# A change to a kernel

A Trainium2 kernel in raw Bass. Each change is traced through the code before it is run; then its result is given, and at the end why.

## The inputs

From the reference program:

~~~python
D_MODEL = 1024
BATCH = 1
SEQ = 512
DEPTH = 1
MLA_HEADS = 8
MLA_NOPE = 64
MLA_ROPE = 32
MLA_QK = MLA_NOPE + MLA_ROPE
MLA_V = 64
Q_LORA = 256
KV_LORA = 128
ROPE_THETA = 10000.0
Q_BLOCK = 128
RWKV_HEADS = 8
RWKV_HEAD = 64
RWKV_WIDTH = RWKV_HEADS * RWKV_HEAD
DECAY_LORA = 64
AAA_LORA = 64
GATE_LORA = 128
RWKV_SLAB = 3 * RWKV_WIDTH + DECAY_LORA + AAA_LORA + GATE_LORA
GN_EPS = 64e-5
IN_SIZES = (Q_LORA, KV_LORA, MLA_ROPE, RWKV_SLAB, D_MODEL, D_MODEL)
D_IN = sum(IN_SIZES)
N_EXPERTS = 32
TOP_K = 4
D_FF = D_MODEL
SWIGLU_LIMIT = 7.0
SWIGLU_ALPHA = 1.702
EXPERT_BLOCK = 128
NORM_EPS = 1e-6
kernel_name = 'hybrid_mla_rwkv7_moe_adaln'
~~~

The reference program's inputs, by name, type and shape:

~~~text
x: float32 [1, 512, 1024]
c: float32 [1, 1024]
positions: int32 [1, 512]
ada_w: float32 [1, 1024, 6144]
ada_b: float32 [1, 6144]
norm_mix_w: float32 [1, 1024]
norm_ffn_w: float32 [1, 1024]
w_in: float32 [1, 1024, 4256]
q_a_norm_w: float32 [1, 256]
w_q_up: float32 [1, 256, 768]
kv_a_norm_w: float32 [1, 128]
w_kv_up: float32 [1, 128, 1024]
q_norm_w: float32 [1, 96]
k_norm_w: float32 [1, 96]
w_o_mla: float32 [1, 512, 1024]
rwkv_mu: float32 [1, 1792]
rwkv_w0: float32 [1, 512]
rwkv_w2: float32 [1, 64, 512]
rwkv_a0: float32 [1, 512]
rwkv_a2: float32 [1, 64, 512]
rwkv_g2: float32 [1, 128, 512]
rwkv_k_k: float32 [1, 512]
rwkv_k_a: float32 [1, 512]
rwkv_r_k: float32 [1, 8, 64]
rwkv_ln_w: float32 [1, 512]
rwkv_ln_b: float32 [1, 512]
rwkv_w_o: float32 [1, 512, 1024]
w_out: float32 [1, 1024, 1024]
w_router: float32 [1, 1024, 32]
b_router: float32 [1, 32]
w_gate_up: float32 [1, 32, 1024, 2048]
b_gate_up: float32 [1, 32, 2048]
w_down: float32 [1, 32, 1024, 1024]
b_down: float32 [1, 32, 1024]
~~~

## The kernel

This version passes the check below. Parts that the changes do not touch are left out, as marked.

~~~python
import math
from contextlib import ExitStack
import concourse.bass as bass
from concourse import mybir
F32 = mybir.dt.float32
F32R = mybir.dt.float32r
I32 = mybir.dt.int32
U32 = mybir.dt.uint32
ALU = mybir.AluOpType
ACT = mybir.ActivationFunctionType
AX_X = mybir.AxisListType.X
P = 128
SEQ, D = 512, 1024
NT, KD = SEQ // P, D // P
# ... lines 15 to 19 left out
FT = WIDTH // P
# ... lines 21 to 34 left out
RING = 3
MIN_JOBS, MAX_JOBS = SEQ * TOP_K // P, (SEQ * TOP_K + N_EXP * (P - 1)) // P
ROWS = {}
# ... lines 38 to 40 left out
    ROWS[_name] = (_n, _k)
    _n += _k
N_ROWS = _n
class Steps:
    def __init__(self, sem, names):
        self.sem, self.value, self.count = sem, {n: i + 1 for i, n in enumerate(names)}, 0
# ... lines 47 to 51 left out
    def at(self, name):
        return self.sem, self.value[name]
def names(fmt, n):
    return [fmt.format(i) for i in range(n)]
class Space:
    def __init__(self, nc, ctx, a):
        self.nc, self.ctx, self.a = nc, ctx, a
    def sb(self, ctx, **shapes):
        return [ctx.enter_context(self.nc.sbuf_tensor(f"sb_{name}", shape, dt)) for name, (shape, dt) in shapes.items()]
    def sem(self, ctx, name):
        return ctx.enter_context(self.nc.semaphore(name))
    def steps(self, ctx, name, order):
# ... lines 64 to 74 stand in the diff
    chunks += [rows(a["w_o_mla"], 0, D), rows(a["rwkv_w_o"], 0, D)]
# ... lines 76 to 82 stand in the diff
def load_chunk(g, eng, i):
    eng.dma_start(slot(g, i), g.chunks[i]).then_inc(g.ring_in[i % RING], 16)
# ... lines 85 to 111 stand in the diff
            for name, (at, k) in ROWS.items():
                src = flat.get(name)
                if src is None:
# ... lines 115 to 138 stand in the diff
        @block.scalar
# ... lines 140 to 148 stand in the diff
            small(g.freq[:, :], a["inv_freq"].partition_broadcast(P).rearrange("p a n -> p (a n)"))
            sc.dma_start(g.pos[:, :], a["positions"][0].rearrange("(t p) -> p t", p=P), allow_slow_non_contiguous=True).then_inc(g.small_in, 16)
            small(g.w_lo[0:64, :], a["rwkv_w2"][0])
# ... lines 152 to 154 left out
            sc.wait_ge(*vec.at("cols"))
            sc.activation(g.sig[:, :], g.cols[:, 0:KD], ACT.Sigmoid).then_inc(*act("sig"))
            sc.wait_ge(x_in, 16)
            for t in range(NT):
                if t:
                    sc.wait_ge(*act.at(f"sq{t - 1}"))
                sc.activation(unused, g.x[:, t, :], ACT.Square, accum_out=g.ss[:, t:t + 1]).then_inc(*act(f"sq{t}"))
# ... lines 162 to 175 stand in the diff
            ve.memset(g.eps[:, 1:2], GN_EPS).then_inc(g.eps_ready, 1)
            ve.memset(g.ada_b_rows[:, :, :], 0.0).then_inc(*vec("rows"))
            ve.wait_ge(*pe.at("rows"))
            ve.tensor_copy(g.cols[:, :], ps[0][:, 0:N_ROWS]).then_inc(*vec("cols"))
            ve.wait_ge(*act.at("sig"))
            ve.wait_ge(*vec.at("cols"))
            ve.tensor_tensor(g.cond[:, :], g.cols[:, 0:KD], g.sig[:, :], ALU.mult).then_inc(*vec("cond"))
            ve.wait_ge(*pool_s.at("c2"))
# ... lines 184 to 257 stand in the diff
        ins.then_inc(*s(f"c{s.count}"))
        pool.wait_ge(s.sem, s.count)
    def select(dst, pattern, op, fill, base, cm):
# ... lines 261 to 270 left out
        for at in (slice(0, 64), slice(64, P)):
# ... lines 272 to 300 left out
    for dst, n, cm in ((g.iota_row, P, 0), (g.iota_part, 1, 1)):
# ... lines 302 to 304 left out
def phase_project(nc, g):
    with ExitStack() as ctx:
# ... lines 307 to 314 left out
        outs = ["l0", "l1"] + [f"r{i}" for i in f4] + [f"k{i}" for i in f4] + [f"{x}{i}" for i in f4 for x in ("zw", "za")]
        outs += [f"{x}{i}" for x in ("g", "ss", "v", "m", "bo") for i in f4]
        pe = g.steps(ctx, "b_pe", outs)
        exps = [[f"{x}{i}" for x in ("ew", "ep", "ei")] for i in f4]
        act = g.steps(ctx, "b_act", outs[:6] + ["tanh", "sigg"] + outs[6:18] + names("sq{}", 4) + outs[18:26] + exps[0] + exps[1]
                      + ["v0", "v1"] + exps[2] + ["v2", "v3"] + exps[3] + names("m{}", 4))
# ... lines 321 to 323 left out
        vec = g.steps(ctx, "b_vec", ["not_mu", "zero"] + [x for n in lerps[:10] for x in (f"t_{n}", n)] + names("kk0{}", 4)
                      + [x for i in f4 for x in forms(i) + ({1: ["t_v0", "v0", "t_v1", "v1"], 2: ["t_v2", "v2", "t_v3", "v3"]}.get(i, []))]
                      + names("bv{}", 4))
        block = ctx.enter_context(nc.Block())
        bank = {n: g.ps[j % 8] for j, n in enumerate(outs)}
        @block.sync
        def _(sp):
            for i, last in ((LO, "l1"), (LO + 1, "r3"), (LO + 2, "k3"), (LO + 3, "v3"), (MLA, "m3")):
                if i + RING <= MLA:
                    sp.wait_ge(*pe.at(last))
                    load_chunk(g, sp, i + RING)
# ... lines 335 to 343 left out
            def feature(name, chunk, i):
                te.wait_ge(*chunk_loaded(g, chunk))
                w = slot(g, chunk)
                product(name, [(w[:, k, P * i:P * i + P], g.hT[:, k, :]) for k in range(KD)])
# ... lines 348 to 420 left out
        def _(ve):
# ... lines 422 to 425 left out
            def shift(name, dst, mu):
# ... lines 427 to 436 left out
            for i in f4:
                shift(f"k{i}", g.Kt[:, i, :], 4 + i)
# ... lines 439 to 445 stand in the diff
                        shift(f"v{n}", g.v[:, n, :], 8 + n)
                j = i % 2
# ... lines 448 to 451 left out
                ve.tensor_tensor_scan(csum[:, j, :], g.chunk_mask[:, :], sw[:, i, :], 0.0, ALU.mult, ALU.add).then_inc(*vec(f"L{i}"))
# ... lines 453 to 481 left out
def phase_rwkv(nc, g):
    with ExitStack() as ctx:
        fts, pair = range(FT), range(2)
# ... lines 485 to 489 left out
        (g.tok, g.square) = g.sb(ctx, tok=([P, 2, NT, 4, P], F32), square=([P, 2, SEQ], F32))
# ... lines 491 to 497 left out
        T = [by_unit(g.Kt[:, f, :]) for f in fts]
        TT = [by_unit(g.Bt[:, f, :]) for f in fts]
# ... lines 500 to 505 stand in the diff
            for f in fts:
                order += [f"tt{f}{l}"] + ([f"t{f}{l}"] if l < 5 else [f"x0{f}"])
# ... lines 508 to 515 left out
        act_names, vec_names = [], []
        for n in order:
# ... lines 518 to 524 left out
            elif k == "ry":
                vec_names += [f"r{f}{c}" for c in pair]
                act_names += [f"y0_{f}{c}" for c in pair]
            elif k == "eg":
# ... lines 529 to 535 stand in the diff
        vec_names += ["rs"] + [f"{x}{f}" for f in fts for x in ("yn", "ya")]
        act_names += [f"ysq{f}" for f in fts] + ["std"]
        act = g.steps(ctx, "c_act", act_names)
        vec = g.steps(ctx, "c_vec", vec_names)
        block = ctx.enter_context(nc.Block())
        ps = g.ps
        def bank(f, i):
            return ps[f + 4 * i]
        def rows(hh):
            return slice(64 * hh, 64 * hh + 64)
# ... lines 546 to 548 left out
            return slice(P * t + 64 * c, P * t + 64 * c + 64)
        def by_chunk(ap, c):
# ... lines 551 to 556 stand in the diff
                for u in range(UNITS):
                    for c in pair:
                        mm = te.matmul(out[rows(c), 64 * u:64 * u + 64], lhsT[rows(c), u, :], rhs[rows(c), u, :], start=True, stop=True)
                return mm
            for r in pair:
                for f in fts:
                    if r:
                        te.wait_ge(*vec.at(f"gm{f}{r - 1}1"))
# ... lines 565 to 573 left out
            for t in range(NT):
                for f in fts:
                    te.wait_ge(*(act.at(f"tm{f}{t - 2}") if t >= 2 else vec.at(f"gm{f}1{t}")))
                    cols = slice(P * t, P * t + P)
# ... lines 578 to 668 left out
        def _(po):
            def masked(l, f):
                mask = g.level_mask[:, l:l + 1, :].broadcast_to([P, UNITS, 64])
                po.tensor_tensor(off[f][l % 2], gm_all[:, f, :, 0, :], mask, ALU.mult).then_inc(*pool(f"off{f}{l}"))
            for f in fts:
                po.wait_ge(*vec.at(f"gm{f}11"))
                masked(0, f)
                masked(1, f)
            for f in fts:
                po.wait_ge(*pe.at(f"tm{f}3"))
                po.wait_ge(*pool.at(f"off{f}0"))
                eye = g.eye64[:, :].unsqueeze(1).broadcast_to([P, UNITS, 64])
                po.tensor_tensor(TT[f], off[f][0], eye, ALU.add).then_inc(*pool(f"i{f}"))
            for l in range(2, 6):
                for f in fts:
                    po.wait_ge(*(pool.at(f"i{f}") if l == 2 else pe.at(f"xx{f}{l - 2}")))
                    masked(l, f)
            for f in fts:
                po.wait_ge(*vec.at(f"ya{f}"))
                po.tensor_tensor(g.yT[:, f, :], yc_of(f), g.gate[:, f, :], ALU.mult).then_inc(*pool(f"yT{f}"))
        @block.scalar
        def _(sc):
# ... lines 691 to 704 left out
            for f in fts:
                sc.wait_ge(*pe.at(f"y1{f}"))
                for hh in pair:
                    sc.copy(g.x[:, f, 512 * hh:512 * hh + 512], bank(f, hh)[:, :]).then_inc(*act(f"y1{f}{hh}"))
            for f in fts:
                for c in pair:
# ... lines 711 to 716 stand in the diff
                    sc.wait_ge(g.squares_used, f - 1)
                sc.activation(ysq[:, f % 2, :], yc_of(f), ACT.Square).then_inc(*act(f"ysq{f}"))
            sc.wait_ge(*pe.at("var"))
# ... lines 720 to 725 stand in the diff
                    ve.wait_ge(*pe.at(f"gm{f}{r}"))
                    for hh in pair:
# ... lines 728 to 745 stand in the diff
                    src = bank(f, c)[:, :].rearrange("p (t x n) -> p t x n", t=NT, x=2)
                    eye = g.eye64[:, :].unsqueeze(1).broadcast_to([P, NT, 64])
                    w = g.w_end[:, f, :].rearrange("p (t c) -> p t c", t=NT)[:, :, c:c + 1].broadcast_to([P, NT, 64])
                    ve.tensor_tensor(by_chunk(g.Bt[:, f, :], c), src[:, :, 0, :], eye, ALU.add).then_inc(*vec(f"e{f}{c}"))
                    ve.tensor_tensor(by_chunk(g.Kt[:, f, :], c), src[:, :, 1, :], w, ALU.mult).then_inc(*vec(f"g{f}{c}"))
            ve.wait_ge(*pe.at(f"eg{FT - 1}"))
            ve.memset(g.AR[:, :, 0, 0, 0:64], 0.0).then_inc(*vec("s_first"))
            for c in range(NCH - 1):
                for f in fts:
                    ve.wait_ge(*pe.at(f"s{c}_{f}"))
                    at = c + 1
                    dst = g.AR[:, f, at // 2, 0, 64 * (at % 2):64 * (at % 2) + 64]
# ... lines 758 to 776 left out
def phase_mla(nc, g):
    with ExitStack() as ctx:
        (g.w_q, g.w_kv, g.cn, g.cT, g.qk, g.sqk, g.rope, g.v_tok, g.probT, g.o_tok, g.ss2, g.ssn, g.stat, g.trig, g.ang, g.turns,
         g.posf, g.junk2) = g.sb(ctx, w_q=([P, 2, HEADS * QK], F32), w_kv=([P, HEADS * (NOPE + DV)], F32), cn=([P, NT, Q_LORA + KV_LORA], F32),
             cT=([P, 3, SEQ], F32), qk=([P, 2, 2 * HEADS, QK], F32), sqk=([P, 2 * HEADS, QK], F32), rope=([P, 2, 4, 2 * HEADS, HALF], F32),
             v_tok=([P, NT, HEADS * DV], F32), probT=([P, 2, SEQ], F32), o_tok=([P, NT, HEADS * DV], F32),
             ss2=([P, NT, 2], F32), ssn=([P, NT, 2 * HEADS], F32), stat=([P, 4, NT * HEADS], F32), trig=([P, 2, NT, HALF], F32),
# ... lines 784 to 790 stand in the diff
        act = g.steps(ctx, "d_act", [f"{x}{t}" for t in ts for x in ("sqq", "sqk")] + ["stq", "stk"] + names("ct{}", 3) + ["sin"]
                      + [n for t in ts for n in [f"{x}{t}" for x in ("q0_", "q1_", "kn0_", "vv0_", "kn1_", "vv1_", "kr", "sq", "sn")]
# ... lines 793 to 805 stand in the diff
        for u in units:
            pe_names += ([f"s{u + 2}"] if u + 2 < len(units) else []) + [f"pt{u}"] + ([f"o{u - 1}"] if u else [])
        pe_names += [f"o{len(units) - 1}"] + names("ot{}", 4)
        pe = g.steps(ctx, "d_pe", pe_names)
        block = ctx.enter_context(nc.Block())
        ps = g.ps
# ... lines 812 to 821 stand in the diff
                te.wait_ge(*vec.at("ck3" if j == 2 else "cq3"))
# ... lines 823 to 828 stand in the diff
                    if t:
# ... lines 830 to 891 left out
        def _(po):
            for t in ts:
                po.wait_ge(*vec.at(f"nq{t}"))
                x = g.qk[:, t % 2, :, :].rearrange("p (a h) n -> p a h n", a=2)
                for i in range(1):
                    w = g.qk_w[:, :, :].unsqueeze(2).broadcast_to([P, 2, HEADS, QK])
                    po.tensor_tensor(x, x, w, ALU.mult).then_inc(*pool(f"nw{t}"))
        @block.scalar
        def _(sc):
# ... lines 901 to 906 left out
            for i, n, k in ((0, "stq", Q_LORA), (1, "stk", KV_LORA)):
                sc.activation(g.ss2[:, :, i], g.ss2[:, :, i], ACT.Sqrt, bias=g.eps[:, 0:1], scale=1.0 / k).then_inc(*act(n))
            for j in range(3):
                sc.wait_ge(*pe.at(f"ct{j}"))
                w = g.col("q_a_norm_w", j) if j < 2 else g.col("kv_a_norm_w")
                sc.activation(g.cT[:, j, :], ps[j][:, :], ACT.Copy, scale=w).then_inc(*act(f"ct{j}"))
# ... lines 913 to 918 stand in the diff
                    sc.copy(dst, ps[4 + j][0:QK, :].rearrange("p (h n) -> p h n", h=4)).then_inc(*act(f"tq{t}{j}"))
# ... lines 920 to 960 left out
        def _(ve):
# ... lines 962 to 972 left out
            ve.tensor_scalar(g.turns[:, 0, :, :], g.ang[:, :, :], 1.0 / TWO_PI, 0.25, ALU.mult, ALU.add).then_inc(*vec("n0"))
            ve.tensor_scalar(g.turns[:, 1, :, :], g.ang[:, :, :], 1.0 / TWO_PI, None, ALU.mult).then_inc(*vec("n1"))
            ve.wait_ge(*vec.at("n1"))
            ve.tensor_scalar(g.turns[:, :, :, :], g.turns[:, :, :, :], ROUND, None, ALU.add).then_inc(*vec("n2"))
            ve.wait_ge(*vec.at("n2"))
            ve.tensor_scalar(g.turns[:, :, :, :], g.turns[:, :, :, :], -ROUND, None, ALU.add).then_inc(*vec("n3"))
            ve.wait_ge(*vec.at("n3"))
            for j in range(2):
                rest = g.ang[:, :, :]
                for i, part in enumerate(TURN_PARTS):
                    dst = g.trig[:, j, :, :]
                    ve.scalar_tensor_tensor(dst, g.turns[:, j, :, :], -part, rest, ALU.mult, ALU.add).then_inc(*vec(f"r{j}{i}"))
                    ve.wait_ge(*vec.at(f"r{j}{i}"))
                    rest = dst
            ve.tensor_scalar(g.trig[:, 0, :, :], g.trig[:, 0, :, :], TWO_PI / 4, None, ALU.add).then_inc(*vec("shift"))
            ve.wait_ge(*vec.at("shift"))
# ... lines 989 to 994 stand in the diff
                ve.tensor_reduce(g.ssn[:, t, :], g.sqk[:, :, :], AX_X, ALU.add).then_inc(*vec(f"red{t}"))
# ... lines 996 to 1030 left out
def phase_output(nc, g):
    with ExitStack() as ctx:
# ... lines 1033 to 1036 left out
        ks, ts = range(KD), range(NT)
        rows_in = g.sem(ctx, "rows_back")
# ... lines 1039 to 1048 left out
        vec = g.steps(ctx, "e_vec", names("hT{}", 2) + names("ob{}", 4) + ["p0"] + names("ob{}", 8)[4:] + ["p1"]
                      + [x for i in range(4) for x in (f"ga{2 * i}", f"ga{2 * i + 1}", f"p{i + 2}")] + both + names("s{}", 8) + evens)
        block = ctx.enter_context(nc.Block())
# ... lines 1052 to 1054 left out
        def _(sp):
            for i, s, last in ((OA, pe, "oa7"), (OB, pe, "ob7"), (GA, vec, "p1"), (GA + 1, vec, "p3"), (GB, vec, "p5")):
                sp.wait_ge(*s.at(last))
                load_chunk(g, sp, i + RING)
            sp.wait_ge(*vec.at("s7"))
            sp.dma_start(g.x[:, :, :], g.a["x"][0].rearrange("(t p) d -> p t d", p=P)).then_inc(rows_in, 16)
            sp.wait_ge(g.mod_out, 16)
            sp.dma_start(g.mod[:, :, :], g.mod_rows.partition_broadcast(P).rearrange("p a r n -> p (a r) n")).then_inc(rows_in, 16)
# ... lines 1063 to 1188 left out
        self.sem, self.place, self.n, self.done = sem, {s: i + 1 for i, s in enumerate(order)}, len(order), 0
# ... lines 1190 to 1196 left out
    def at(self, name, turn):
        return self.sem, self.n * turn + (self.n + self.place[name])
    def before(self, name, turn):
        return self.sem, self.n * turn + self.place[name]
N_POS, RAW, PARTS = 12, 6, 4
# ... lines 1202 to 1211 left out
    src = w[0][bass.ds(e, 1), 512 * half:512 * half + 512, 512 * n:512 * n + 512]
# ... lines 1213 to 1227 left out
        rows = g.route_rows[:, :]
# ... lines 1229 to 1238 left out
        ss, rstd = rows[:, 2720:2724], rows[:, 2724:2728]
# ... lines 1240 to 1245 left out
        square = g.mod[:, 0, :]
        ts, ks = range(NT), range(KD)
        pe = g.steps(ctx, "f_pe", names("h{}", KD) + ["lg", "rank", "count", "js", "base", "table", "total", "tok", "wT"])
        act = g.steps(ctx, "f_act", names("sq{}", NT) + ["std"] + names("h{}", KD)[0::2] + names("ex{}", NT))
        vec = g.steps(ctx, "f_vec", ["rstd"] + [x for t in ts for x in (f"g{t}", f"s{t}")] + names("h{}", KD)[1::2] + ["bias_up", "bias_hi", "bias_lo", "lg"]
                      + names("max{}", NT) + names("mi{}", NT) + ["idx", "neg", "inv", "prob", "choice", "mask", "mask2"]
                      + ["later2a", "later2b", "counts", "b0", "b1", "b2", "b3", "js", "jg", "je", "lt", "table",
                         "base", "rank", "placed", "place", "place_i", "slot_i", "job_i", "slot_f", "job_f", "in_slot", "in_job", "in_tok",
                         "tab", "nb", "goal", "tok", "chosen", "weight", "wT"] + [f"d{t}{k}" for t in ts for k in range(PE_BACK)])
        pool = g.steps(ctx, "f_pool", ["bias", "job_of", "x_slot", "spare"])
        bias_in = g.sem(ctx, "bias_in")
        block = ctx.enter_context(nc.Block())
        ps = g.ps
        @block.sync
        def _(sp):
            sp.wait_ge(*pool.at("bias"))
            for i in range(2):
                at = slice(N_EXP * i, N_EXP * i + N_EXP)
                sp.dma_start(g.bias_raw[at, :], g.a["b_gate_up"][0]).then_inc(bias_in, 16)
            sp.dma_start(g.b_down[:, :], g.a["b_down"][0]).then_inc(bias_in, 16)
            for t in ts:
                sp.wait_ge(*vec.at(f"s{t}"))
                sp.dma_start(g.h2_rows[P * t:P * t + P, :], h2[:, t, :]).then_inc(g.h2_out, 16)
            sp.wait_ge(*vec.at("tab"))
            sp.wait_ge(*pe.at("lg"))
            sp.wait_ge(g.h2_out, 16 * NT)
            first = sp.value_load(g.table[0:1, 1:2], min_val=0, max_val=N_EXP - 1)
            for i, p in enumerate(FIRST):
                load_weights(g, sp, p, i, first)
            for p in range(4):
                load_weights(g, sp, p, CHUNK_AT[p], first)
        @block.gpsimd
        def _(po):
            po.memset(g.bias_raw[64:P, :], 0.0).then_inc(*pool("bias"))
            po.memset(g.job_of[64:P, :], 0.0).then_inc(*pool("job_of"))
            po.wait_ge(*pool.at("job_of"))
            po.memset(g.x_slot[:, :], 0.0).then_inc(*pool("x_slot"))
            po.wait_ge(*pool.at("x_slot"))
            po.iota(g.goal_now[:, :], [[1, 1]], base=SEQ * TOP_K, channel_multiplier=1).then_inc(*pool("spare"))
            po.wait_ge(*pool.at("spare"))
            po.wait_ge(g.h2_out, 16 * NT)
            po.wait_ge(*vec.at("tok"))
            gather_rows(g, po, g.row_of[:, 0:1])
        @block.scalar
        def _(sc):
            for t in ts:
                if t:
                    sc.wait_ge(*act.at(f"sq{t - 1}"))
                sc.activation(square, g.x[:, t, :], ACT.Square, accum_out=ss[:, t:t + 1]).then_inc(*act(f"sq{t}"))
            sc.wait_ge(*act.at("sq3"))
            sc.activation(rstd, ss, ACT.Sqrt, bias=g.eps[:, 0:1], scale=1.0 / D).then_inc(*act("std"))
            for k in ks[0::2]:
                sc.wait_ge(*pe.at(f"h{k}"))
                sc.copy(h2T[:, k, :], ps[k][:, :]).then_inc(*act(f"h{k}"))
            sc.wait_ge(*vec.at("neg"))
            for t in ts:
                sc.activation(ex[:, t, :], top[:, t, 0:TOP_K], ACT.Exp, bias=neg[:, t:t + 1], accum_out=total[:, t:t + 1]).then_inc(*act(f"ex{t}"))
# ... lines 1303 to 1386 left out
            then(ve.tensor_copy(job_end, ps[5][0:64, 0:64]), "js")
# ... lines 1388 to 1426 left out
        pair = ([P, KD, P], F32R)
# ... lines 1428 to 1432 left out
        ps = g.ps
# ... lines 1434 to 1436 left out
        vec = Turns(g.sem(ctx, "m_vec"), ["tl0", "uc1", "ac1", "tl1", "uc2", "ac2", "xl0", "bp", "tl2", "uc3", "ac3", "xl1", "tl3", "goal",
                                          "uc0", "ac0"])
# ... lines 1439 to 1442 left out
        x_in, y_out = g.x_in, g.sem(ctx, "y_out")
# ... lines 1444 to 1451 left out
        block = ctx.enter_context(nc.Block())
# ... lines 1453 to 1456 left out
        def loaded(p, turn):
            return raw_in[p % RAW], 32 * turn + (16 if p < 4 else 32 if p < 10 else 48)
# ... lines 1459 to 1490 left out
            def features(i, bank):
                for j in range(4):
                    mm = te.transpose(ps[bank][:, P * j:P * j + P], g.x_slot[:, 512 * i + P * j:512 * i + P * j + P], g.ident[:, :])
                return mm
# ... lines 1495 to 1650 left out
        def _(po):
            def tick(i):
                po.tensor_tensor(g.tick[:, i:i + 1], g.ones[:, 0:1], g.ones[:, 0:1], ALU.mult).then_inc(ticked, 1)
            jobs = job_count(po)
            po.wait_ge(*first_pe.at("xt1"))
            gather_rows(g, po, g.row_of[:, 1:2])
            with po.Fori(0, jobs) as turn:
                po.wait_ge(*act.at("y1", turn))
                po.wait_ge(*vec.before("goal", turn))
                po.wait_ge(ticked, 2 * turn + 1)
                tick(0)
                scatter_rows(g, po, y_out)
                po.wait_ge(row_ready, turn + 1)
                tick(1)
                gather_rows(g, po, g.row[:, 0:1])
            po.wait_ge(*last_act.at("y1"))
            po.wait_ge(last_goal, 1)
            scatter_rows(g, po, y_out)
# ... lines 1669 to 1704 left out
                def activation(n):
                    ve.wait_ge(*act.at(f"gc{n}", turn))
                    clipped(n).then_inc(*vec(f"uc{n}"))
                    ve.wait_ge(*vec.at(f"uc{n}", turn))
                    activated(n).then_inc(*vec(f"ac{n}"))
# ... lines 1710 to 1761 left out
def decoder_layer(nc, a, out):
    with ExitStack() as ctx:
        g = Space(nc, ctx, a)
        g.out = out
        g.chunks = ring_chunks(a)
        (g.x, g.mod, g.cols, g.eps, g.ones, g.ident, g.head_ones, g.later, g.iota_row, g.iota_part, g.goal, g.b_router,
         g.w_router) = g.sb(ctx, x=([P, NT, D], F32), mod=([P, 4, D], F32), cols=([P, N_ROWS], F32), eps=([P, 2], F32),
             ones=([P, P], F32), ident=([P, P], F32), head_ones=([P, P], F32), later=([P, P], F32),
             iota_row=([P, P], F32), iota_part=([P, 1], F32), goal=([P, NT, TOP_K], F32), b_router=([P, N_EXP], F32),
             w_router=([P, KD, N_EXP], F32))
# ... lines 1772 to 1783 stand in the diff
            phase_adaln(nc, g)
            (g.mla_in, g.yT) = g.sb(mixer, mla_in=([P, NT, MLA_IN], F32), yT=([P, FT, SEQ], F32))
# ... lines 1786 to 1803 left out
            g.x_in = g.sem(moe, "x_in")
# ... lines 1805 to 1827 left out
~~~

## The check

Each version is built for the chip and then run in the instruction-level simulator with its race detector on. The run must end, and the outputs must be finite and agree with the reference within bounds. A version can fail by a data race, a semaphore race, a deadlock, NaN or inf, wrong values, a read of memory that it has not written, or a refusal by the build. The simulator fills memory that was never written with NaN and refuses most reads of bytes that still belong to an earlier tile.

## Change 1, to the kernel above

~~~diff
--- before.py
+++ after.py
@@ -64,11 +64,13 @@
         return Steps(self.sem(ctx, name), order)
     def col(self, name, i=0):
         return self.cols[:, ROWS[name][0] + i:ROWS[name][0] + i + 1]
+def ada_chunk(a, j, lo=0, hi=D):
+    return a["ada_w"][0, lo:hi, 512 * j:512 * j + 512].rearrange("(k p) n -> p k n", p=P)
 def ring_chunks(a):
     def rows(w, lo, hi):
         return w[0, :, lo:hi].rearrange("(k p) n -> p k n", p=P)
     slab = MLA_IN
-    chunks = [rows(a["ada_w"], 512 * j, 512 * j + 512) for j in range(12)]
+    chunks = [ada_chunk(a, j) for j in range(RING)]
     chunks += [rows(a["w_in"], slab + 3 * WIDTH, slab + SLAB)]
     chunks += [rows(a["w_in"], slab + 512 * j, slab + 512 * j + 512) for j in range(3)]
     chunks += [rows(a["w_in"], 0, MLA_IN)]
@@ -76,7 +78,7 @@
     chunks += [rows(a["w_in"], GATES + 512 * j, GATES + 512 * j + 512) for j in range(4)]
     chunks += [rows(a["w_out"], 512 * j, 512 * j + 512) for j in range(2)]
     return chunks
-ADA0, LO, RKV, MLA, OA, OB, GA, GB, WOUT, N_CHUNKS = 0, 12, 13, 16, 17, 18, 19, 21, 23, 25
+ADA0, LO, RKV, MLA, OA, OB, GA, GB, WOUT, N_CHUNKS = 0, 3, 4, 7, 8, 9, 10, 12, 14, 16
 def slot(g, i):
     k, n = g.chunks[i].shape[1:]
     return g.ring[:, i % RING, 0:k * n].rearrange("p (k n) -> p k n", k=k)
@@ -85,27 +87,31 @@
 def chunk_loaded(g, i):
     return g.ring_in[i % RING], 16 * (i // RING + 1)
 PE_K = 4
+LATE = 8
 def phase_adaln(nc, g):
     a = g.a
     with ExitStack() as ctx:
-        (g.stage, g.cond, g.sig, g.rep, g.ada_b_rows, g.ada_sum, g.mod1, g.ffn_w_row, g.xn, g.ss, g.rstd, g.mod1_cols, g.gain) = g.sb(
-            ctx, stage=([N_ROWS, P], F32), cond=([P, KD], F32), sig=([P, KD], F32), rep=([P, PE_K, P], F32),
+        (g.stage, g.sig, g.rep, g.ada_b_rows, g.ada_sum, g.mod1, g.xn, g.ss, g.rstd, g.mod1_cols, g.gain, g.ada_last) = g.sb(
+            ctx, stage=([N_ROWS, P], F32), sig=([P, KD], F32), rep=([P, PE_K, P], F32),
             ada_b_rows=([P, 4, 512], F32), ada_sum=([P, 2, 512], F32), mod1=([P, 4, 512], F32),
-            ffn_w_row=([P, D], F32), xn=([P, NT, D], F32), ss=([P, NT], F32), rstd=([P, NT], F32),
-            mod1_cols=([P, 2 * KD], F32), gain=([P, KD], F32))
-        rows_in, x_in = (g.sem(ctx, n) for n in ("rows_in", "x_in"))
+            xn=([P, NT, D], F32), ss=([P, NT], F32), rstd=([P, NT], F32),
+            mod1_cols=([P, 2 * KD], F32), gain=([P, KD], F32), ada_last=([P, KD, 512], F32))
+        rows_in, x_in, last_in = (g.sem(ctx, n) for n in ("rows_in", "x_in", "last_in"))
         row_in = [g.sem(ctx, f"ada_row_in{i}") for i in range(4)]
         pool_s = g.steps(ctx, "a_consts", names("c{}", N_CONSTS))
-        accs = range(PE_K, KD)
-        def acc_names(j):
-            return [f"a{j}_{k}" for k in accs]
-        vec_after = {2: ["rstd"], 5: names("mcol{}", 4) + ["gain"], 6: names("h{}", 4), 7: names("h{}", KD)[4:], 10: ["g2"]}
-        vec = g.steps(ctx, "a_vec", ["rows", "cols", "cond"] + names("r{}", PE_K) + [x for j in range(12) for x in acc_names(j) + vec_after.get(j, [])])
-        act = g.steps(ctx, "a_act", ["sig"] + ["sq0", "sq1", "sq2", "sq3", "std"] + [x for j in range(12) for x in [f"mod{j}"] + (names("xn{}", NT) if j == 1 else [])])
-        pe = g.steps(ctx, "a_pe", ["rows"] + [x for j in range(12) for x in [f"k{j}", f"p{j}"] + (names("mcol{}", 4) if j == 4 else []) + (names("h{}", KD) if j == 5 else [])])
+        accs, js, ks = range(PE_K, KD), range(4), range(KD)
+        vec = g.steps(ctx, "a_vec", ["rows", "cols", "cond"] + names("r{}", PE_K) + [x for j in js for x in [f"a{j}_{k}" for k in accs] + (["rstd"] if j == 2 else [])]
+                      + ["mcol", "gain"] + names("h{}", KD)[0::2])
+        act = g.steps(ctx, "a_act", ["sig", "sq0", "sq1", "sq2", "sq3", "std", "mod0", "mod1"] + names("xn{}", NT) + ["mod2", "mod3"] + names("h{}", KD)[1::2])
+        pe = g.steps(ctx, "a_pe", ["rows"] + [x for j in range(3) for x in (f"k{j}", f"p{j}")] + names("h{}", 6) + ["k3", "p3", "mcol", "h6", "h7"])
         ps = g.ps
         block = ctx.enter_context(nc.Block())
+        bank_of = (4, 5, 6, 7, 2, 3, 4, 5)
         unused = g.hT[:, 0:2, :].rearrange("p a n -> p (a n)")
+        def weights(j):
+            return slot(g, j) if j < RING else g.ada_last[:, :, :]
+        def loaded(j):
+            return chunk_loaded(g, j) if j < RING else (last_in, 16)
         @block.sync
         def _(sp):
             flat = {"c": a["c"], "mu": a["rwkv_mu"], "r_k": a["rwkv_r_k"][0].rearrange("h n -> (h n)").unsqueeze(0)}
@@ -115,24 +121,17 @@
                     src = a[name if name in a else "rwkv_" + name]
                 sp.dma_start(g.stage[at:at + k, :], src.rearrange("a (k p) -> (a k) p", p=P)).then_inc(rows_in, 16)
             load_chunk(g, sp, 0)
-            def load_row(j):
-                sp.dma_start(g.ada_b_rows[0:1, j % 4, :], a["ada_b"][:, 512 * j:512 * j + 512]).then_inc(row_in[j % 4], 16)
             sp.wait_ge(*vec.at("rows"))
-            for j in range(4):
-                load_row(j)
+            for j in js:
+                sp.dma_start(g.ada_b_rows[0:1, j, :], a["ada_b"][:, 512 * j:512 * j + 512]).then_inc(row_in[j], 16)
             load_chunk(g, sp, 1)
             sp.dma_start(g.x[:, :, :], a["x"][0].rearrange("(t p) d -> p t d", p=P)).then_inc(x_in, 16)
             load_chunk(g, sp, 2)
-            for i in range(RING, 12 + RING):
-                j = i - RING
-                sp.wait_ge(*pe.at(f"k{j}"))
-                sp.wait_ge(*vec.at(f"a{j}_{KD - 1}"))
-                load_chunk(g, sp, i)
-                if j + 4 < 12:
-                    load_row(j + 4)
-            sp.wait_ge(*vec.at("g2"))
-            sp.wait_ge(*act.at("mod11"))
-            sp.dma_start(g.mod_rows, g.mod[0:1, :, :]).then_inc(g.mod_out, 16)
+            sp.dma_start(g.ada_last[:, :, :], ada_chunk(a, 3)).then_inc(last_in, 16)
+            for i in range(RING):
+                sp.wait_ge(*pe.at(f"k{i}"))
+                sp.wait_ge(*vec.at(f"a{i}_{KD - 1}"))
+                load_chunk(g, sp, i + RING)
         @block.gpsimd
         def _(pool):
             make_constants(nc, g, pool, pool_s)
@@ -140,9 +139,6 @@
         def _(sc):
             def small(dst, src):
                 sc.dma_start(dst, src).then_inc(g.small_in, 16)
-                g.n_small += 16
-            g.n_small = 0
-            small(g.ffn_w_row[:, :], a["norm_ffn_w"].partition_broadcast(P).rearrange("p a n -> p (a n)"))
             for i, n in enumerate(("q_norm_w", "k_norm_w")):
                 small(g.qk_w[:, i, :], a[n].partition_broadcast(P).rearrange("p a n -> p (a n)"))
             small(g.b_router[:, :], a["b_router"].partition_broadcast(P).rearrange("p a n -> p (a n)"))
@@ -162,14 +158,20 @@
             sc.wait_ge(*act.at(f"sq{NT - 1}"))
             sc.wait_ge(g.eps_ready, 1)
             sc.activation(g.rstd[:, :], g.ss[:, :], ACT.Sqrt, bias=g.eps[:, 0:1], scale=1.0 / D).then_inc(*act("std"))
-            for j in range(12):
+            def modulation(j):
                 sc.wait_ge(*pe.at(f"p{j}"))
-                dst = g.mod1[:, j, :] if j < 4 else g.mod[:, (j - 4) // 2, (j % 2) * 512:(j % 2) * 512 + 512]
-                sc.copy(dst, ps[1 + j % 3][:, :]).then_inc(*act(f"mod{j}"))
-                if j == 1:
-                    sc.wait_ge(*vec.at("rstd"))
-                    for t in range(NT):
-                        sc.activation(g.xn[:, t, :], g.x[:, t, :], ACT.Copy, scale=g.rstd[:, t:t + 1]).then_inc(*act(f"xn{t}"))
+                sc.copy(g.mod1[:, j, :], ps[1 + j % 3][:, :]).then_inc(*act(f"mod{j}"))
+            modulation(0)
+            modulation(1)
+            sc.wait_ge(*vec.at("rstd"))
+            for t in range(NT):
+                sc.activation(g.xn[:, t, :], g.x[:, t, :], ACT.Copy, scale=g.rstd[:, t:t + 1]).then_inc(*act(f"xn{t}"))
+            modulation(2)
+            modulation(3)
+            sc.wait_ge(*vec.at("gain"))
+            for k in ks[1::2]:
+                sc.wait_ge(*pe.at(f"h{k}"))
+                sc.activation(g.hT[:, k, :], ps[bank_of[k]][:, :], ACT.Identity, bias=g.mod1_cols[:, k:k + 1], scale=g.gain[:, k:k + 1]).then_inc(*act(f"h{k}"))
         @block.vector
         def _(ve):
             ve.memset(g.eps[:, 0:1], NORM_EPS)
@@ -184,74 +186,66 @@
             ve.wait_ge(*vec.at("cond"))
             for k in range(PE_K):
                 ve.tensor_scalar(g.rep[:, k, :], g.ones[:, :], g.cond[:, k:k + 1], None, ALU.mult).then_inc(*vec(f"r{k}"))
-            def accumulate(j):
-                ve.wait_ge(*chunk_loaded(g, j))
-                ve.wait_ge(row_in[j % 4], 16 * (j // 4 + 1))
+            for j in js:
+                ve.wait_ge(*loaded(j))
+                ve.wait_ge(row_in[j], 16)
                 if j >= 2:
                     ve.wait_ge(*pe.at(f"p{j - 2}"))
-                before = g.ada_b_rows[:, j % 4, :]
+                before = g.ada_b_rows[:, j, :]
                 for k in accs:
-                    ve.scalar_tensor_tensor(g.ada_sum[:, j % 2, :], slot(g, j)[:, k, :], g.cond[:, k:k + 1], before, ALU.mult, ALU.add).then_inc(*vec(f"a{j}_{k}"))
+                    ve.scalar_tensor_tensor(g.ada_sum[:, j % 2, :], weights(j)[:, k, :], g.cond[:, k:k + 1], before, ALU.mult, ALU.add).then_inc(*vec(f"a{j}_{k}"))
                     if k < KD - 1:
                         ve.wait_ge(*vec.at(f"a{j}_{k}"))
                     before = g.ada_sum[:, j % 2, :]
-            def columns(q):
-                ve.wait_ge(*pe.at(f"mcol{q}"))
-                src = ps[4 + q][:, :].rearrange("p (b n) -> p b n", b=4)[:, :, 0]
-                ve.tensor_copy(g.mod1_cols[:, 4 * q:4 * q + 4], src).then_inc(*vec(f"mcol{q}"))
-            def feature(k):
-                ve.wait_ge(*pe.at(f"h{k}"))
-                ve.tensor_scalar(g.hT[:, k, :], ps[4 + k % 4][:, :], g.gain[:, k:k + 1], g.mod1_cols[:, k:k + 1],
-                                 ALU.mult, ALU.add).then_inc(*vec(f"h{k}"))
-            for j in range(12):
-                accumulate(j)
                 if j == 2:
                     ve.wait_ge(*act.at("std"))
                     ve.reciprocal(g.rstd[:, :], g.rstd[:, :]).then_inc(*vec("rstd"))
-                if j == 5:
-                    for q in range(4):
-                        columns(q)
-                    ve.wait_ge(*vec.at("mcol3"))
-                    at = ROWS["norm_mix_w"][0]
-                    ve.scalar_tensor_tensor(g.gain[:, :], g.mod1_cols[:, KD:2 * KD], 1.0, g.cols[:, at:at + KD], ALU.add, ALU.mult).then_inc(*vec("gain"))
-                if j == 6:
-                    ve.wait_ge(*vec.at("gain"))
-                if j in (6, 7):
-                    for k in range(4 * (j - 6), 4 * (j - 6) + 4):
-                        feature(k)
-                if j == 10:
-                    ve.wait_ge(g.small_in, 16 * 10)
-                    ve.wait_ge(*act.at("mod9"))
-                    ve.scalar_tensor_tensor(g.mod[:, 2, :], g.mod[:, 2, :], 1.0, g.ffn_w_row[:, :], ALU.add, ALU.mult).then_inc(*vec("g2"))
+            ve.wait_ge(*pe.at("mcol"))
+            ve.tensor_copy(g.mod1_cols[:, :], ps[0][:, 0:2 * KD]).then_inc(*vec("mcol"))
+            ve.wait_ge(*vec.at("mcol"))
+            at = ROWS["norm_mix_w"][0]
+            ve.scalar_tensor_tensor(g.gain[:, :], g.mod1_cols[:, KD:2 * KD], 1.0, g.cols[:, at:at + KD], ALU.add, ALU.mult).then_inc(*vec("gain"))
+            ve.wait_ge(*vec.at("gain"))
+            for k in ks[0::2]:
+                ve.wait_ge(*pe.at(f"h{k}"))
+                ve.tensor_scalar(g.hT[:, k, :], ps[bank_of[k]][:, :], g.gain[:, k:k + 1], g.mod1_cols[:, k:k + 1],
+                                 ALU.mult, ALU.add).then_inc(*vec(f"h{k}"))
         @block.tensor
         def _(te):
             te.wait_ge(rows_in, 16 * len(ROWS))
             te.wait_ge(*pool_s.at("c2"))
             te.transpose(ps[0][:, 0:N_ROWS], g.stage[:, :], g.ident[0:N_ROWS, 0:N_ROWS]).then_inc(*pe("rows"))
             te.wait_ge(*vec.at(f"r{PE_K - 1}"))
-            for j in range(12):
-                te.wait_ge(*chunk_loaded(g, j))
+            def modulation(j):
+                te.wait_ge(*loaded(j))
                 if j >= 3:
                     te.wait_ge(*act.at(f"mod{j - 3}"))
                 out = ps[1 + j % 3][:, :]
                 for k in range(PE_K):
-                    mm = te.matmul(out, g.rep[:, k, :], slot(g, j)[:, k, :], start=(k == 0), stop=False)
+                    mm = te.matmul(out, g.rep[:, k, :], weights(j)[:, k, :], start=(k == 0), stop=False)
                 mm.then_inc(*pe(f"k{j}"))
                 te.wait_ge(*vec.at(f"a{j}_{KD - 1}"))
                 te.matmul(out, g.ones[:, :], g.ada_sum[:, j % 2, :], start=False, stop=True).then_inc(*pe(f"p{j}"))
-                if j == 4:
-                    for q in range(4):
-                        te.wait_ge(*act.at(f"mod{q}"))
-                        for b in range(4):
-                            mm = te.transpose(ps[4 + q][:, 128 * b:128 * b + 128], g.mod1[:, q, 128 * b:128 * b + 128], g.ident[:, :])
-                        mm.then_inc(*pe(f"mcol{q}"))
-                if j == 5:
-                    te.wait_ge(*act.at(f"xn{NT - 1}"))
-                    for k in range(KD):
-                        te.wait_ge(*vec.at(f"h{k - 4}" if k >= 4 else f"mcol{k}"))
-                        for t in range(NT):
-                            mm = te.transpose(ps[4 + k % 4][:, P * t:P * t + P], g.xn[:, t, P * k:P * k + P], g.ident[:, :])
-                        mm.then_inc(*pe(f"h{k}"))
+            def features(k):
+                for t in range(NT):
+                    mm = te.transpose(ps[bank_of[k]][:, P * t:P * t + P], g.xn[:, t, P * k:P * k + P], g.ident[:, :])
+                mm.then_inc(*pe(f"h{k}"))
+            for j in range(3):
+                modulation(j)
+            te.wait_ge(*act.at(f"xn{NT - 1}"))
+            for k in range(5):
+                features(k)
+            te.wait_ge(*act.at("mod2"))
+            features(5)
+            modulation(3)
+            te.wait_ge(*act.at("mod3"))
+            for i in range(2 * KD):
+                mm = te.matmul(ps[0][:, i:i + 1], g.mod1[0:1, i // 4, P * (i % 4):P * (i % 4) + P], g.ones[0:1, 0:1], start=True, stop=True)
+            mm.then_inc(*pe("mcol"))
+            te.wait_ge(*vec.at("h0"))
+            features(6)
+            te.wait_ge(*act.at("h1"))
+            features(7)
 N_CONSTS = 96
 def make_constants(nc, g, pool, s):
     def step(ins):
@@ -439,7 +433,6 @@
             for i in f4:
                 ve.wait_ge(*vec.at(f"k{i}"))
                 ve.tensor_scalar(g.Bt[:, i, :], g.Kt[:, i, :], g.col("k_k", i), None, ALU.mult).then_inc(*vec(f"kk0{i}"))
-            ve.wait_ge(g.mod_out, 16)
             for i in f4:
                 if i >= 2:
                     for n in (2 * i - 4, 2 * i - 3):
@@ -500,6 +493,15 @@
         off = [[by_unit(g.x[:, f, 512 * i:512 * i + 512]) for i in pair] for f in fts]
         Y1 = [by_unit(g.x[:, f, :]) for f in fts]
         LEVELS = range(1, 6)
+        staged = g.mod[:, :, :].rearrange("p (b k) (a n) -> p b (k a) n", b=2, n=512)
+        bias_rows = (g.w_lo, g.w_g)
+        late_in, bias_in = ([g.sem(ctx, f"{n}{i}") for i in pair] for n in ("late_in", "late_bias_in"))
+        late_ops = [f"ad{j}{k}" for j in range(LATE) for k in range(KD)]
+        spots = [f"gm{f}11" for f in fts for _ in range(2)] + [f"t{f}{l}" for l in range(1, 5) for f in fts for _ in range(2)]
+        spots += [f"tt{f}5" for f in fts for _ in range(3)] + [f"r{f}1" for f in fts for _ in range(3)]
+        late_at = {}
+        for n, spot in zip(late_ops, spots, strict=True):
+            late_at.setdefault(spot, []).append(n)
         order = [f"gm{f}{r}" for r in pair for f in fts] + [f"tm{f}{t}" for t in range(NT) for f in fts] + names("tr{}", FT)
         for l in LEVELS:
             order += [f"xx{f}{l}" for f in fts]
@@ -529,7 +531,7 @@
                 vec_names += [f"{x}{f}{c}" for c in pair for x in "eg"]
             else:
                 vec_names.append(n)
-        vec_names += ["s_first"]
+        vec_names = ["zero0", "zero1"] + [x for n in vec_names for x in [n] + late_at.get(n, [])] + ["s_first"]
         for c in range(NCH - 1):
             vec_names += [f"s{c}_{f}" for f in fts] + ([f"lb{c}"] if c < FT else [])
         vec_names += [f"y{f}" for f in fts] + [f"mean{f}" for f in fts]
@@ -551,6 +553,25 @@
             return ap.rearrange("p (t c n) -> p t c n", t=NT, c=2)[:, :, c, :]
         def yc_of(f):
             return g.Bt[:, f, :]
+        @block.sync
+        def _(sp):
+            def bias(j):
+                sp.dma_start(bias_rows[j % 2][0:1, :], g.a["ada_b"][:, 512 * (j + 4):512 * (j + 4) + 512]).then_inc(bias_in[j % 2], 16)
+            def part(j):
+                sp.wait_ge(*vec.at(f"ad{j}{KD - 1}"))
+                sp.dma_start(g.mod_parts[j], g.square[:, j % 2, :]).then_inc(g.parts_out, 16)
+            sp.wait_ge(*vec.at("zero1"))
+            for j in range(LATE):
+                if j >= 2:
+                    sp.wait_ge(*vec.at(f"ad{j - 2}0"))
+                bias(j)
+                for h in pair:
+                    if j:
+                        sp.wait_ge(*vec.at(f"ad{j - 1}{4 * h + 3}"))
+                    sp.dma_start(staged[:, h], ada_chunk(g.a, j + 4, 512 * h, 512 * h + 512)).then_inc(late_in[h], 16)
+                    if h and j:
+                        part(j - 1)
+            part(LATE - 1)
         @block.tensor
         def _(te):
             def blocks(out, lhsT, rhs):
@@ -711,6 +732,7 @@
                     sc.wait_ge(*vec.at(f"r{f}{c}"))
                     src = bank(f, c)[:, :].rearrange("p (t x n) -> p t x n", t=NT, x=2)[:, :, 1, :]
                     sc.copy(by_chunk(g.v[:, f, :], c), src).then_inc(*act(f"y0_{f}{c}"))
+            sc.wait_ge(g.parts_out, 16 * LATE)
             for f in fts:
                 sc.wait_ge(*vec.at(f"mean{f}"))
                 if f >= 2:
@@ -720,6 +742,22 @@
             sc.activation(g.inv_dev[:, :], ps[4][0:HEADS, :], ACT.Sqrt, bias=g.eps[0:HEADS, 1:2], scale=1.0 / DV).then_inc(*act("std"))
         @block.vector
         def _(ve):
+            def late(spot):
+                for n in late_at.get(spot, []):
+                    j, k = int(n[2]), int(n[3])
+                    acc, before = g.square[:, j % 2, :], bias_rows[j % 2][:, :]
+                    if k % 4 == 0:
+                        ve.wait_ge(late_in[k // 4], 16 * (j + 1))
+                    if k:
+                        ve.wait_ge(*vec.at(f"ad{j}{k - 1}"))
+                        before = acc
+                    else:
+                        ve.wait_ge(bias_in[j % 2], 16 * (j // 2 + 1))
+                        if j >= 2:
+                            ve.wait_ge(g.parts_out, 16 * (j - 1))
+                    ve.scalar_tensor_tensor(acc, staged[:, k // 4, k % 4, :], g.cond[:, k:k + 1], before, ALU.mult, ALU.add).then_inc(*vec(n))
+            for i in pair:
+                ve.memset(bias_rows[i][:, :], 0.0).then_inc(*vec(f"zero{i}"))
             mask = g.gram_mask[:, :, :].rearrange("p a n -> p (a n)").unsqueeze(1).broadcast_to([P, 4, 128])
             for r in pair:
                 for f in fts:
@@ -728,18 +766,21 @@
                         u = NT * hh + 2 * r
                         dst = gm_all[:, f, u:u + 2, :, :].rearrange("p u x n -> p (u x n)").rearrange("p (a n) -> p a n", a=4)
                         ve.tensor_tensor(dst, bank(f, hh)[:, :].rearrange("p (a n) -> p a n", a=4), mask, ALU.mult).then_inc(*vec(f"gm{f}{r}{hh}"))
+                    late(f"gm{f}{r}1")
             for l in LEVELS:
                 for f in fts:
                     ve.wait_ge(*pe.at(f"t{f}{l}" if l < 5 else f"tt{f}{l}"))
                     ve.tensor_tensor(g.Bt[:, f, :], bank(f, 1)[:, :], g.Bt[:, f, :], ALU.add).then_inc(*vec(f"tt{f}{l}"))
                     if l < 5:
                         ve.tensor_tensor(g.Kt[:, f, :], bank(f, 0)[:, :], g.Kt[:, f, :], ALU.add).then_inc(*vec(f"t{f}{l}"))
+                    late(f"t{f}{l}" if l < 5 else f"tt{f}{l}")
             for f in fts:
                 ve.wait_ge(*pe.at(f"ry{f}"))
                 for c in pair:
                     src = bank(f, c)[:, :].rearrange("p (t x n) -> p t x n", t=NT, x=2)[:, :, 0, :]
                     dst = g.AR[:, f, :, 1, 64 * c:64 * c + 64]
                     ve.tensor_tensor(dst, src, dst, ALU.add).then_inc(*vec(f"r{f}{c}"))
+                late(f"r{f}1")
             for f in fts:
                 ve.wait_ge(*pe.at(f"eg{f}"))
                 for c in pair:
@@ -784,7 +825,10 @@
              ang=([P, NT, HALF], F32), turns=([P, 2, NT, HALF], F32), posf=([P, NT], F32), junk2=([P, Q_LORA], F32))
         qkT = [buf[0:QK, :, :].rearrange("p a (b n) -> p (a b) n", n=SEQ) for buf in (g.x, g.mod)]
         prob = g.qk[:, 0, :, :].rearrange("p h n -> p (h n)").rearrange("p (a n) -> p a n", n=SEQ)
-        w_in = g.sem(ctx, "mla_weights_in")
+        w_in, parts_in, ffn_in = (g.sem(ctx, n) for n in ("mla_weights_in", "parts_in", "ffn_in"))
+        parts = g.mod[:, :, :].rearrange("p a (b n) -> p (a b) n", n=512)
+        ffn_row = g.oT[0:1, 0:2, :].rearrange("p a n -> p (a n)")
+        lates = range(LATE)
         ts, units = range(NT), range(NT * HEADS)
         SCALE = float(QK) ** -0.5
         maxs, negs, sums, rsums = (g.stat[:, i, :] for i in range(4))
@@ -793,13 +837,13 @@
                          + ([f"tq{t - 1}{j}" for j in range(4)] if t else [])] + names("tq3{}", 4) + [x for u in units for x in [f"ex{u}"] + ([f"pc{u - 1}"] if u else [])]
                       + [f"pc{len(units) - 1}"] + names("ot{}", 4))
         vec = g.steps(ctx, "d_vec", ["rc"] + [f"{x}{t}" for t in ts for x in ("cq", "ck")] + ["posf"] + names("ang{}", NT)
-                      + ["n0", "n1", "n2", "n3"] + [f"r{j}{i}" for j in range(2) for i in range(3)] + ["shift", "cl0", "cl1"]
+                      + ["n0", "n1", "n2", "n3"] + [f"r{j}{i}" for j in range(2) for i in range(3)] + ["shift", "cl0", "cl1"] + names("md{}", LATE) + ["g2"]
                       + [f"{x}{t}" for t in ts for x in ("red", "rn", "nq", "c1_", "s2_", "c2_", "s1_", "o1_", "o2_")]
                       + [x for u in units for x in ([f"ov{u - 3}"] if u >= 3 else []) + [f"mx{u}", f"ng{u}"] + ([f"rs{u - 1}"] if u else [])] + [f"rs{len(units) - 1}", f"ov{len(units) - 3}", f"ov{len(units) - 2}", f"ov{len(units) - 1}"])
         pool = g.steps(ctx, "d_pool", names("nw{}", NT))
         outs = [f"{x}{t}" for t in ts for x in ("q0_", "q1_", "kv0_", "kv1_")]
         tqs = [f"tq{t}{j}" for t in ts for j in range(4)]
-        pe_names = names("ct{}", 3) + outs[0:4]
+        pe_names = names("ct{}", 3) + names("md{}", LATE) + outs[0:4]
         for t in ts:
             pe_names += outs[4 * (t + 1):4 * (t + 2)] + tqs[4 * t:4 * t + 4]
         pe_names += ["s0", "s1"]
@@ -812,10 +856,15 @@
         last = len(units) - 1
         @block.sync
         def _(sp):
+            sp.wait_ge(g.parts_out, 16 * LATE)
+            sp.dma_start(parts, g.mod_parts.rearrange("j p n -> p j n")).then_inc(parts_in, 16)
+            sp.dma_start(ffn_row, g.a["norm_ffn_w"]).then_inc(ffn_in, 16)
             sp.dma_start(g.w_q[:, :, :], g.a["w_q_up"][0].rearrange("(k p) n -> p k n", p=P)).then_inc(w_in, 16)
             sp.dma_start(g.w_kv[:, :], g.a["w_kv_up"][0]).then_inc(w_in, 16)
             for i in range(OA, OA + RING):
                 load_chunk(g, sp, i)
+            sp.wait_ge(*vec.at("g2"))
+            sp.dma_start(g.mod_rows, g.mod[0:1, :, :]).then_inc(g.mod_out, 16)
         @block.tensor
         def _(te):
             for j in range(3):
@@ -823,6 +872,11 @@
                 for t in ts:
                     mm = te.transpose(ps[j][:, P * t:P * t + P], g.cn[:, t, P * j:P * j + P], g.ident[:, :])
                 mm.then_inc(*pe(f"ct{j}"))
+            te.wait_ge(parts_in, 16)
+            for j in lates:
+                if j >= 4:
+                    te.wait_ge(*vec.at(f"md{j - 4}"))
+                te.matmul(ps[4 + j % 4][0:1, :], g.ones[:, 0:1], parts[:, j, :], start=True, stop=True).then_inc(*pe(f"md{j}"))
             def up(t):
                 at = slice(P * t, P * t + P)
                 for i in range(2):
@@ -913,6 +967,8 @@
             sc.wait_ge(*vec.at("cl1"))
             sc.activation(g.trig[:, :, :, :], g.turns[:, :, :, :], ACT.Sin).then_inc(*act("sin"))
             def turned(t):
+                if t == 0:
+                    sc.wait_ge(g.mod_out, 16)
                 for j in range(4):
                     sc.wait_ge(*pe.at(f"tq{t}{j}"))
                     dst = qkT[j // 2][:, 4 * (j % 2):4 * (j % 2) + 4, P * t:P * t + P]
@@ -989,6 +1045,12 @@
             ve.tensor_scalar(g.turns[:, :, :, :], g.trig[:, :, :, :], PI_BELOW, None, ALU.min).then_inc(*vec("cl0"))
             ve.wait_ge(*vec.at("cl0"))
             ve.tensor_scalar(g.turns[:, :, :, :], g.turns[:, :, :, :], -PI_BELOW, None, ALU.max).then_inc(*vec("cl1"))
+            for j in lates:
+                ve.wait_ge(*pe.at(f"md{j}"))
+                ve.tensor_copy(parts[0:1, j, :], ps[4 + j % 4][0:1, :]).then_inc(*vec(f"md{j}"))
+            ve.wait_ge(*vec.at(f"md{LATE - 1}"))
+            ve.wait_ge(ffn_in, 16)
+            ve.scalar_tensor_tensor(g.mod[0:1, 2, :], g.mod[0:1, 2, :], 1.0, ffn_row, ALU.add, ALU.mult).then_inc(*vec("g2"))
             for t in ts:
                 x = g.qk[:, t % 2, :, :]
                 ve.wait_ge(*act.at(f"sq{t}"))
@@ -1772,12 +1834,14 @@
         g.ps = [ctx.enter_context(nc.psum_tensor(f"bank{i}", [P, 512], F32)) for i in range(8)]
         g.small_in, g.eps_ready = g.sem(ctx, "small_in"), g.sem(ctx, "eps_ready")
         g.mod_out = g.sem(ctx, "mod_out")
+        g.mod_parts = nc.dram_tensor("mod_parts", (LATE, P, 512), F32, kind="Internal").ap()
+        g.parts_out = g.sem(ctx, "parts_out")
         g.mod_rows = nc.dram_tensor("mod_rows", (1, 4, D), F32, kind="Internal").ap()
         g.ring_in = [g.sem(ctx, f"ring_in{i}") for i in range(RING)]
         with ExitStack() as mixer:
-            (g.ring, g.hT, g.eye64, g.gram_mask, g.causal, g.chunk_mask, g.level_mask, g.by_head, g.from_head, g.qk_w, g.freq, g.pos,
+            (g.ring, g.cond, g.hT, g.eye64, g.gram_mask, g.causal, g.chunk_mask, g.level_mask, g.by_head, g.from_head, g.qk_w, g.freq, g.pos,
              g.w_lo, g.w_g) = g.sb(
-                mixer, ring=([P, RING, 4096], F32), hT=([P, KD, SEQ], F32), eye64=([P, 64], F32), gram_mask=([P, 2, 64], F32),
+                mixer, ring=([P, RING, 4096], F32), cond=([P, KD], F32), hT=([P, KD, SEQ], F32), eye64=([P, 64], F32), gram_mask=([P, 2, 64], F32),
                 causal=([P, P], F32), chunk_mask=([P, SEQ], F32), level_mask=([P, 6, 64], F32), by_head=([P, FT, HEADS], F32),
                 from_head=([HEADS, FT, P], F32), qk_w=([P, 2, QK], F32), freq=([P, HALF], F32), pos=([P, NT], I32),
                 w_lo=([P, WIDTH], F32), w_g=([P, WIDTH], F32))
~~~

### Trace

1. Hunks in order.
   - `ring_chunks`: 12 ada chunks become 3, and chunk indices shift.
   - `phase_adaln`: four blocks, new `ada_last`, `last_in`, `bank_of`; `n_small`, `ffn_w_row` and the `small_in` wait go.
   - `phase_project`: loses `ve.wait_ge(g.mod_out, 16)`.
   - `phase_rwkv`: a `sync` block and `late` on the vector engine; `staged` on `g.mod`, `bias_rows` on `w_lo`/`w_g`, accumulators in `g.square`, semaphores `late_in`, `bias_in`, `parts_out`.
   - `phase_mla`: `parts`, `ffn_row`, eight `md` matmuls into banks 4 to 7, `g2`, `mod_out`.
   - `decoder_layer`: DRAM `mod_parts`, `parts_out`, and `cond` moved to the mixer scope.

2. Ring indices. Chunks: 3 ada, LO 3, RKV 4 to 6, MLA 7, OA 8, OB 9, GA 10 and 11, GB 12 and 13, WOUT 14 and 15, total 16. The constants agree. In adaln the sync loop loads 3, 4, 5 after `k0..k2` and `a{i}_7`, so both readers of each slot are done. `ring_in[0]` then goes to 32, and `chunk_loaded(3)` asks for 16 * 2. These agree.

3. Adaln banks. `modulation` uses banks 1, 2, 3, then 1 after `act.at("mod0")`. Do features meet an undrained bank? Features 0 to 3 use banks 4 to 7. Feature 4 uses bank 2, behind `xn3`, which follows `mod1` on scalar. Feature 5 uses bank 3 behind `mod2`. Features 6 and 7 reuse banks 4 and 5 behind `h0` (vector) and `h1` (scalar). Bank 0 was read by `cols`, and `r3` follows that on the same vector chain. No bank is reused early.

4. The column matmuls: 16 outputs of one column in bank 0, each `start=True`. Does one start destroy a neighbour? The Trainium skill's PSUM page says that flag clears written-bits over the bank, not data, and nothing accumulates afterwards, so all 16 columns survive. Operands are row 0 of `mod1` [1,128] and `ones[0:1,0:1]`, after `mod3`. Legal and written.

5. Adaln waiting order. Vector finishes `a3_7` before `mcol`; scalar finishes `mod3` before `gain`; tensor needs `p3`, `mod3`, then `h0`, `h1`. `h0` needs `gain`, which needs `mcol`, issued earlier by tensor. No cycle. `unused` writes `hT[:, 0:2]` during Square, well before `h0`, which is ordered through `std`, `rstd`, `xn3`.

6. The removed `ve.wait_ge(g.small_in, 16 * 10)` also covered `w_lo`, `qk_w` and others. Does another wait cover the nine loads left? The lines that use `w_lo` in `phase_project` are left out, so this stays open.

7. The late schedule. Spots: gm 4*2 = 8, `t` 4*4*2 = 32, `tt5` 4*3 = 12, `r` 4*3 = 12, total 64 = 8*8, so the strict zip holds. The code calls `late` after the matching spot increment, and `vec_names` inserts the names at the same place.

8. `late_in[h]`: the load for j waits on `ad{j-1}{4h+3}`. That operation follows, on vector, a `late_in[h]` wait for 16*j. So at most one load per semaphore is in flight. For h=1, j=1: sync waits `ad07`, whose predecessor `ad04` waited for 16. Clean. `bias_in[j % 2]`: bias(2) waits `ad00`, which waited for bias(0). Clean as well.

9. `parts_out` is a single semaphore for eight DMAs. Lines: `part(j)` waits `ad{j}7`, then `sp.dma_start(g.mod_parts[j], g.square[:, j % 2, :]).then_inc(g.parts_out, 16)`. The reuse guard is `if j >= 2: ve.wait_ge(g.parts_out, 16 * (j - 1))`. Can two parts be in flight at an intermediate wait?
   - j=0: no part yet. j=1: sync issues loads, waits `ad07`, issues part(0). `ad10` has no `parts_out` wait.
   - j=2: sync waits `ad10`, issues bias(2), waits `ad13`, loads half 0, waits `ad17`, loads half 1, issues part(1). Nothing here waits for part(0) to land.
   - Vector at `ad20` waits `late_in[0]` >= 48, `bias_in[0]` >= 32, `parts_out` >= 16. After `ad17` both part(0) and part(1) can be moving while this wait stands.
   
   The value 16 is meant to be part(0)'s full count, but part(1)'s increments reach the same semaphore.

10. Does anything order part(1) after that wait, or part(0) before part(1)? Part(1)'s condition is `ad17`, earlier in the vector stream than the `ad20` wait. Part(0) and part(1) share the sync queue, yet the Trainium skill's DMA page says completion is not FIFO per issuing engine, that up to 16 engines post their +1 separately, and that two DMAs in flight on one semaphore let the wait pass early. So, counting `parts_out` alone, 16 may be reached with, for instance, 12 from part(0) and 4 from part(1).

11. Middle and last trips. j=5: wait 64 wants parts 0 to 3; part(4) is issued after `ad47`, and `ad40` only demanded 48, parts 0 to 2. So parts 3 and 4 can overlap. j=7: wait 96 wants parts 0 to 5, while part(6) can be in flight. The pattern occurs for every j from 2 to 7. The consequence is that `ad{j}0` may overwrite `g.square[:, j % 2, :]` while part(j-2) still reads it.

12. Are the other waits on it sound? Scalar's and MLA's `16 * LATE` = 128 are totals, and need every part. `ysq`, presumably the other use of `square`, stays behind that total. Deadlock in the late chain: `ad{j}0` needs part(j-2), issued in trip j-1 before bias(j); no cycle.

13. MLA. `parts` is loaded after 128; PE `md0..3` fill banks 4 to 7, `md4..7` wait `md{j-4}` from vector. Vector writes `parts[0:1, j]` only after `md{j}` read it. `g2` is fp32 on partition 0 with `ffn_in` waited; then `mod_rows` is written, and `turned(0)` waits `mod_out` before scalar overwrites `g.mod`. The order closes. `cond` outlives adaln through its new scope.

14. Weighing. The likely fault is the intermediate wait on `parts_out`, which increments of two DMAs in flight reach. Its data overlap in `g.square` is the same fault seen from memory. The open place is `small_in`, whose loss could show as a data race in projection, but the deciding lines are hidden. The forecast is a semaphore race at `ve.wait_ge(g.parts_out, 16 * (j - 1))`, first at j = 2.

Verdict before the run: it fails with a semaphore race (chance of passing: 14 in 100).

### Result

The version failed with a data race.

~~~text
RaceCondition: Single-core race (core 0)
READ(sb_w_lo) without proper synchronization with prior op WRITE(sb_w_lo) that updates small_in to 96, but this READ only waited on small_in >= 0. The prior op is SDMA packets on HWDGE queue of Activation (qActDynamicHW) engines 0,1,2,3,4,5,6,7,8,9,10,11,12,13,14,15 (#5 on engine 0).
Prior Instruction I-248 : ACT DMACopy out=[dt.float32@sb_w_lo_set:[[512, 64], [1, 512]]] in=[dt.float32@in_rwkv_w2_dram_set:[[512, 64], [1, 512]]] queue=qActDynamicHW mode=Copy oob_is_err=True cce_op=AluOpType.bypass single_packet=False ant_dge_precooked=False  update:S[small_in]+=16
Current Instruction I-563 :  PE Matmult wait:S[b_act]>=3 out=[dt.float32@bank2_set:[[512, 128], [1, 512]]] in=[dt.float32@sb_wa_set:[[512, 64], [1, 512]], dt.float32@sb_w_lo_set:[[512, 64], [1, 128]]] start_tensor_calc=True stop_tensor_calc=True tile_size=(64, 128) tile_position=(0, 0)  update:S[b_pe]++1
~~~

## Trying a fix

Step 6 raised this place but left it open. In the message, 96 is what the ACT load of `w_lo` brings `small_in` to: it is sixth after two norm weights, `b_router`, `freq` and `pos`. The PE matmul waits only for `b_act` and has `small_in` >= 0. The change deleted `ve.wait_ge(g.small_in, 16 * 10)` with the `ffn_w_row` load, so no wait covers the remaining loads. Ten less one leaves nine, total 144; three are likely in left-out lines. A repair needs that full count before projection. Placed before `mcol` on vector, it precedes `gain` and `h0`, which scalar and tensor await. Steps 9 to 11 also hold: `parts_out` mixes unordered increments, so the repair makes each part await its predecessors.

~~~diff
--- before.py
+++ after.py
@@ -201,4 +201,5 @@
                     ve.wait_ge(*act.at("std"))
                     ve.reciprocal(g.rstd[:, :], g.rstd[:, :]).then_inc(*vec("rstd"))
+            ve.wait_ge(g.small_in, 16 * 9)
             ve.wait_ge(*pe.at("mcol"))
             ve.tensor_copy(g.mod1_cols[:, :], ps[0][:, 0:2 * KD]).then_inc(*vec("mcol"))
@@ -560,4 +561,6 @@
             def part(j):
                 sp.wait_ge(*vec.at(f"ad{j}{KD - 1}"))
+                if j:
+                    sp.wait_ge(g.parts_out, 16 * j)
                 sp.dma_start(g.mod_parts[j], g.square[:, j % 2, :]).then_inc(g.parts_out, 16)
             sp.wait_ge(*vec.at("zero1"))
~~~

The vector wait covers all nine loads before any later phase reads them, and scalar issues those loads without needing vector's later steps. For `parts_out`, part(j) now starts after 16 * j, so its increments follow everything the earlier wait counted; the preceding part is already issued, so no cycle arises. The risks are a tenth load in hidden lines, which would leave 144 short of the total, and hidden users of `g.mod` or banks 4 to 7. A pass is likelier than not. Chance of passing: 77 in 100.

The patched version passed the check.

The pass shows that the two hunks together satisfy the check, though the patched version was not run on a chip. It cures the `small_in` fault. The `parts_out` hunk was not tested alone, so the run does not prove that it was needed; it gives up the overlap of two parts in flight. That three of the nine loads stand in left-out lines is a guess, marked as likely; the pass agrees with the count.

## Why change 1 failed

The rule is in the Trainium skill's DMA page: only the full completion count shows that a DMA's data has landed. Before the change, `a11_7` followed the vector wait that stood before `g2`, and the tensor engine waited for `a11_7` before `p11`, so every later matmul came after the loads. A chip could read stale `w_lo` too; the load is issued early, so that is possible rather than certain (not run).

The trace in hindsight. Step 6 met the real cause and let it go: "The lines that use `w_lo` in `phase_project` are left out, so this stays open." It left room for an unprinted wait, and step 14 then ranked the hole below the wait on `parts_out`.

Printed lines gave evidence without those readers. The diff removes the only printed `small_in` wait and puts none back. `ve.memset(bias_rows[i][:, :], 0.0)` rewrites `w_lo`, and the pool's `nw` product reads `g.qk_w` after waiting only for `nq{t}`.

The semaphore race that steps 9 to 11 describe does not follow: before the wait at `ad20` the vector engine waits for `late_in[0]` to reach 48, which needs a load that sync issues after part(0) on the same queue, so part(0)'s increments have landed by then. The message says nothing of `parts_out`. In the patched version `sp.wait_ge(g.parts_out, 16 * j)` puts each part after the increments that the vector wait counts.

Two further details in those steps are false, and "Steps 9 to 11 also hold" in the fix says too much. In step 9, sync waits for `ad00` before `bias(2)`, as step 8 has it, and not for `ad10`. Step 11's consequence, which step 14 repeats as a data overlap in `g.square`, does not follow. Before `ad{j}0` the vector engine also waits for `late_in[0]` to reach 16 * (j + 1), which needs the whole first half-load of trip j. Sync issues that load after part(j-2) on the same queue, and both DMAs spread 128 partitions over the same 16 engines. Within one ring a later packet's write comes after an earlier packet's read, so part(j-2) has read `g.square` by then. The count on `parts_out` holds too: by the DMA page an engine's increment lands only after every earlier write from that engine, part(j-2)'s increment included.

To carry over. When a change deletes a wait on a shared load semaphore, list every buffer whose load that wait covered and find, for each later access, another wait or chain of waits that still orders it after the load.
